# A change to a kernel

A Trainium2 kernel in raw Bass. Each change is traced through the code before it is run; then its result is given, and at the end why.

## The inputs

From the reference program:

~~~python
D_MODEL = 2048
BATCH = 1
SEQ = 1024
DEPTH = 1
HEAD_DIM = 64
MIX_WIDTH = D_MODEL
A_WIDTH = 3 * MIX_WIDTH // 8
A_HEADS = A_WIDTH // HEAD_DIM
DILATED_BRANCHES = ((128, 1), (512, 4), (2048, 16))
BAND_BLOCK = 128
B_WIDTH = MIX_WIDTH // 4
B_HEADS = B_WIDTH // HEAD_DIM
FOX_BLOCK = 128
C_VWIDTH = MIX_WIDTH - A_WIDTH - B_WIDTH
C_HEADS = 4
C_DV = C_VWIDTH // C_HEADS
C_DK = C_DV // 2
C_KWIDTH = C_HEADS * C_DK
GATE_RANK = 16
GATE_TEMP = 16.0
GLA_CHUNK = 64
RMS_EPS = 1e-6
IN_SPLITS = (A_WIDTH, A_WIDTH, A_WIDTH, A_WIDTH,
             B_WIDTH, B_WIDTH, B_WIDTH, B_WIDTH, B_HEADS,
             C_KWIDTH, C_KWIDTH, C_VWIDTH, C_VWIDTH, GATE_RANK)
IN_WIDTH = int(sum(IN_SPLITS))
SPLIT_IDX = [int(i) for i in np.cumsum(IN_SPLITS)[:-1]]
kernel_name = "hymba_style_dilated_fox_gla_hybrid"
_drawn_inputs = setup_inputs
def setup_inputs(seed: int = 0) -> dict:
    key = jax.random.key(seed)
    ks = jax.random.split(key, 13)
    nrm = jax.random.normal
    f32 = jnp.float32
    x = nrm(ks[0], (BATCH, SEQ, D_MODEL), f32)
    norm_g = 1.0 + 0.02 * nrm(ks[1], (DEPTH, D_MODEL), f32)
    w_in = nrm(ks[2], (DEPTH, D_MODEL, IN_WIDTH), f32) * D_MODEL ** -0.5
    a_q_gain = 1.0 + 0.02 * nrm(ks[3], (DEPTH, HEAD_DIM), f32)
    a_k_gain = 1.0 + 0.02 * nrm(ks[4], (DEPTH, HEAD_DIM), f32)
    b_q_gain = 1.0 + 0.02 * nrm(ks[5], (DEPTH, HEAD_DIM), f32)
    b_k_gain = 1.0 + 0.02 * nrm(ks[6], (DEPTH, HEAD_DIM), f32)
    fox_bias = (jnp.linspace(0.0, 6.0, B_HEADS, dtype=f32)[None, :]
                + 0.1 * nrm(ks[7], (DEPTH, B_HEADS), f32))
    gla_gate_up = nrm(ks[8], (DEPTH, GATE_RANK, C_KWIDTH), f32) * GATE_RANK ** -0.5
    gla_gate_bias = 0.1 * nrm(ks[9], (DEPTH, C_KWIDTH), f32)
    gla_out_gain = 1.0 + 0.02 * nrm(ks[10], (DEPTH, C_DV), f32)
    w_out = nrm(ks[11], (DEPTH, MIX_WIDTH, D_MODEL), f32) * MIX_WIDTH ** -0.5
    return {"x": x, "norm_g": norm_g, "w_in": w_in, "a_q_gain": a_q_gain,
            "a_k_gain": a_k_gain, "b_q_gain": b_q_gain, "b_k_gain": b_k_gain,
            "fox_bias": fox_bias, "gla_gate_up": gla_gate_up, "gla_gate_bias": gla_gate_bias,
            "gla_out_gain": gla_out_gain, "w_out": w_out}
def setup_inputs(seed=0):
    import zlib
    import numpy as np
    out = dict(_drawn_inputs(seed))
    spreads = {}
    factors = {'norm_g': 3.716,
     'a_q_gain': 8.0,
     'a_k_gain': 8.0,
     'b_q_gain': 8.0,
     'b_k_gain': 8.0,
     'gla_gate_bias': 3.785,
     'gla_out_gain': 8.0}
    for name, (base, spread) in spreads.items():
        noise = np.random.default_rng([zlib.crc32(name.encode()), seed]).standard_normal(out[name].shape)
        drawn = base * np.exp(spread * noise) if base else spread * noise
        out[name] = __import__('jax').numpy.asarray(drawn.astype(out[name].dtype))
    for name, factor in factors.items():
        out[name] = (out[name] * factor).astype(out[name].dtype)
    return out
~~~

## The kernel

This version passes the check below. Parts that the changes do not touch are left out, as marked.

~~~python
import concourse.bass as bass
from concourse import mybir
from contextlib import ExitStack
P = 128
SEQ = 1024
D_MODEL = 2048
KT = D_MODEL // P
NT = SEQ // P
HALF = 512
HEAD = 64
A_WIDTH = 768
B_WIDTH = 512
# ... lines 13 to 19 left out
A_PAIRS = A_WIDTH // P
B_PAIRS = B_WIDTH // P
# ... lines 22 to 32 left out
HALF_JOBS = 4
AHEAD = HALF_JOBS // 2
# ... lines 35 to 37 left out
PAIR_GROUPS = 4
# ... lines 39 to 44 left out
S_LOOP_B = S_B0 + PAIR_GROUPS
S_LAST_Z = S_LOOP_B + PAIR_GROUPS * (B_PAIRS - 1)
GROUPS = S_LAST_Z + 1
PAIRS = A_PAIRS + B_PAIRS
LAST = PAIRS - 1
Q_OUT = 4 * (GROUPS + AHEAD)
# ... lines 51 to 64 left out
GATE_HI, GATE_LO, GATE_HI_AGAIN, GATE_ROWS = 0, 32, 64, 64 + RANK
GATE_COLS = SEQ + C_K
SLOTS = 8 * PAIR_GROUPS
SLOT_SCORE = [1, 3, 4, 6, 8, 10, 11, 13, 16, 18, 19, 21, 23, 25, 27, 28]
SLOT_SCALE = [s + 1 for s in SLOT_SCORE]
SLOT_TURN = [s + 2 for s in SLOT_SCORE]
SLOT_PRODUCT = [min(s + 2, after) for s, after in zip(SLOT_TURN, SLOT_TURN[1:] + [SLOTS])]
SLOT_VALUES, SLOT_STACK1, SLOT_BOUND, SLOT_GATE, SLOT_SILU, SLOT_GATED = (0, 1), 2, 4, 5, 7, 8
VALUES_OF_FIRST = (3, 4)
LAST_BOUND, LAST_GATE, LAST_SILU = 15, 16, 18
SLOT_SQUARE = (14, 16, 20, 22)
SLOT_ROOT = (18, 24)
SLOT_STACK0 = 26
# ... lines 78 to 87 stand in the diff
    out += [("turn", j) for j in range(ITEMS) if SLOT_TURN[j] == slot]
    out += [("scale", j) for j in range(ITEMS) if SLOT_SCALE[j] == slot]
    out += [("score", j) for j in range(ITEMS) if SLOT_SCORE[j] == slot]
    out += [("stack1", 0)] * (slot == SLOT_STACK1) + [("bound", 0)] * (slot == SLOT_BOUND)
    out += [("gate", 0)] * (slot == SLOT_GATE) + [("silu", 0)] * (slot == SLOT_SILU)
    out += [("gated", 0)] * (slot == SLOT_GATED)
    if last_pair(pair):
        out += [("last bound", 0)] * (slot == LAST_BOUND) + [("last gate", 0)] * (slot == LAST_GATE)
        out += [("last silu", 0)] * (slot == LAST_SILU)
    out += [("sum", m) for m in range(4) if SLOT_SQUARE[m] + 1 == slot]
    out += [("root", i) for i in range(2) if SLOT_ROOT[i] == slot]
    out += [("square", m) for m in range(4) if SLOT_SQUARE[m] == slot]
    out += [("stack0", 0)] * (slot == SLOT_STACK0)
# ... lines 101 to 115 left out
def early_at(slot):
    return [n for n in range(EARLY) if EARLY_SLOT[n] == slot]
def first_pair(pair):
    return isinstance(pair, int) and pair == 0
def last_pair(pair):
    return isinstance(pair, int) and pair == LAST
# ... lines 122 to 125 left out
def build(nc, x, norm_g, w_in, a_q_gain, a_k_gain, b_q_gain, b_k_gain, fox_bias,
# ... lines 127 to 132 left out
    mixed = nc.dram_tensor("mixed_scratch", (D_MODEL, SEQ), F32, kind="Internal").ap()
# ... lines 134 to 136 left out
    with ExitStack() as ctx:
        def sb(name, shape, dt=F32, scope=ctx):
            return scope.enter_context(nc.sbuf_tensor(name, shape, dt))
        def sem(name):
            return ctx.enter_context(nc.semaphore(name))
# ... lines 142 to 150 left out
        act_hi = sb("act_hi", [P, KT, SEQ], F32R)
        act_lo = sb("act_lo", [P, KT, SEQ], F32R)
# ... lines 153 to 219 left out
        raw = sb("raw", [P, 2, SEQ], scope=pairs)
# ... lines 221 to 227 left out
        vz = sb("vz", [P, SEQ], scope=pairs)
        q_st = sb("q_st", [P, 2, SEQ], F32R, scope=pairs)
        gates = ExitStack()
        last_gate = sb("last_gate", [P, SEQ], scope=gates)
        gates.close()
        k_hi = sb("k_hi", [P, 2, SEQ], F32R, scope=pairs)
        k_lo = sb("k_lo", [P, 2, SEQ], F32R, scope=pairs)
        v_st = sb("v_st", [P, 2, NT, P], F32R, scope=pairs)
        prob = sb("prob", [P, 2, SEQ], scope=pairs)
        pt_hi = sb("pt_hi", [P, SEQ], F32R, scope=pairs)
        pt_lo = sb("pt_lo", [P, SEQ], F32R, scope=pairs)
        o_full = sb("o_full", [P, SEQ], scope=pairs)
        pairs.close()
        sq_wide = sq[:, :, :].rearrange("p a b -> p (a b)")
        last = ExitStack()
        _held = sb("held", [P, 2, SEQ], scope=last)
# ... lines 244 to 249 stand in the diff
            sem(n) for n in "consts levels_ready eps_ready gains_in small_in g_in rounded_consts".split())
        x_squared, x_logged, x_rooted, x_normed, x_turned, x_hi_done, x_lo_done = (
            sem(n) for n in "x_squared x_logged x_rooted x_normed x_turned x_hi_done x_lo_done".split())
        dist_chain, ws_hi_done, ws_lo_done, small_done, small_out, small_saved, lf_step, c_done = (
            sem(n) for n in "dist_chain ws_hi_done ws_lo_done small_done small_out small_saved lf_step c_done".split())
        c_saved, k_zeroed = sem("c_saved"), sem("k_zeroed")
        hi_done, lo_done, quarter_done, half_done, evac_done = (
            sem(n) for n in "hi_done lo_done quarter_done half_done evac_done".split())
        q_in, k_in, v_in, z_in, sq_done, sq_lo_done, ssq_done = (
            sem(n) for n in "q_in k_in v_in z_in sq_done sq_lo_done ssq_done ".split())
        normed, qh_done, ql_done, kh_done, k_other_done, kl_done, v_turned, vh_done = (
            sem(n) for n in "normed qh_done ql_done kh_done k_other_done kl_done v_turned vh_done".split())
        vl_done, z_bounded, gate_chain, sigmoid_done, silu_done, ssq_logged, root_done = (
            sem(n) for n in "vl_done z_bounded gate_chain sigmoid_done silu_done ssq_logged root_done".split())
        s_done, masked, exp_done, recip_done, prob_done, t_done, pth_done, ptl_done = (
            sem(n) for n in "s_done masked exp_done recip_done prob_done t_done pth_done ptl_done".split())
        pv_done, o_moved, o_summed, o_done, mixed_saved = (
            sem(n) for n in "pv_done o_moved o_summed o_done mixed_saved".split())
        gla_rank_in, gla_up_in, gla_bias_in, gla_q_in, gla_k_in, gla_v_in, gla_z_in, gla_saved = (
            sem(n) for n in "gla_rank_in gla_up_in gla_bias_in gla_q_in gla_k_in gla_v_in gla_z_in gla_saved".split())
        gla_gate, gla_sum, gla_abs, gla_exp, gla_log, gla_min, gla_a, gla_scan = (
            sem(n) for n in "gla_gate gla_sum gla_abs gla_exp gla_log gla_min gla_a gla_scan".split())
        gla_scaled = sem("gla_scaled")
        gate_zeroed, gate_in, gate_rounded, gate_lows, gate_saved = (
            sem(n) for n in "gate_zeroed gate_in gate_rounded gate_lows gate_saved".split())
        gla_diag, gla_zero, gla_diff, gla_decay, gla_ql, gla_kl, gla_lv, gla_put = (
            sem(n) for n in "gla_diag gla_zero gla_diff gla_decay gla_ql gla_kl gla_lv gla_put".split())
        gla_vt, gla_vcopy, gla_eb, gla_qe, gla_ldiff, gla_le, gla_ke, gla_kt = (
            sem(n) for n in "gla_vt gla_vcopy gla_eb gla_qe gla_ldiff gla_le gla_ke gla_kt".split())
        gla_kcopy, gla_ds, gla_state = (
            sem(n) for n in "gla_kcopy gla_ds gla_state".split())
        gla_o, gla_ocopy, gla_osq, gla_ln, gla_rstd, gla_norm, gla_ot, gla_ez = (
            sem(n) for n in "gla_o gla_ocopy gla_osq gla_ln gla_rstd gla_norm gla_ot gla_ez".split())
        gla_zb, gla_sigmoid, gla_silu, gla_out = (
            sem(n) for n in "gla_zb gla_sigmoid gla_silu gla_out".split())
        mix_hi, mix_lo, out_ready, out_summed, partial_ready, partial_summed = (
            sem(n) for n in "mix_hi mix_lo out_ready out_summed partial_ready partial_summed".split())
        bias_in = [sem("bias_landed0"), sem("bias_landed1")]
        w_in_sem = [sem("w_landed0"), sem("w_landed1")]
# ... lines 289 to 295 stand in the diff
        @block.sync
        def _(sp):
            def load_quarter(s, kq, col):
                sp.wait_ge(lo_done, 4 * (s + AHEAD) + kq - 1)
                load_weights(kq, col)
            def load_weights(kq, col):
                sp.dma_start(w_raw[:, kq % 2, :].rearrange("p (k c) -> p k c", k=4),
                             w_in_k[:, 4 * kq:4 * kq + 4, bass.ds(col, P)]).then_inc(w_in_sem[kq % 2], 16)
            def load_rows(dst, row, n, name):
                sp.dma_start(dst, proj[bass.ds(row, n), :]).then_inc(name, 16)
            def saved(s):
                for th in range(2):
                    sp.wait_ge(proj_saved[th], 16 * (s + 1))
            def load_x(t):
# ... lines 310 to 353 left out
            with sp.Fori(AHEAD, C_ALONE) as s:
                for kq in range(4):
                    load_quarter(s, kq, COL_CQ + s * P)
            def store_head(c):
                sp.wait_ge(gla_out, 2 * (c + 1))
                sp.dma_start(mixed[bass.ds(A_WIDTH + B_WIDTH + c * C_DV, C_DV), :].rearrange("(h p) t -> p h t", p=C_DK),
# ... lines 360 to 409 left out
            def load_gate(pair, row):
                saved(S_LAST_Z if last_pair(pair) else S_LOOP_A + PAIR_GROUPS * pair + 3)
                load_rows(vz[:], row, P, z_in)
            def load_q(pair, base, row):
                sp.wait_ge(qh_done, 2 * pair)
                sp.wait_ge(ql_done, 2 * pair)
                saved_of(pair, 0)
                load_rows(raw[:, 0, :], base + row, P, q_in)
            def load_k(pair, base, stride, row):
                sp.wait_ge(kh_done, 2 * pair)
                sp.wait_ge(k_other_done, 2 * pair)
                sp.wait_ge(kl_done, 2 * pair)
                saved_of(pair, 1)
                load_rows(raw[:, 1, :], base + stride + row, P, k_in)
            def load_values(pair, base, stride, row):
                if not (isinstance(pair, int) and pair < 2):
                    sp.wait_ge(mixed_saved, 16 * (pair - 1))
                saved_of(pair, 2)
                sp.wait_ge(normed, 2 * (pair + 1))
                load_rows(sq_wide, base + 2 * stride + row, P, v_in)
                if base == COL_B:
                    sp.wait_ge(masked, ITEMS * (pair - 1) + NT)
                    load_bias(pair, 0)
            def load_bias(pair, h):
# ... lines 434 to 440 stand in the diff
                    for kq in kqs:
                        load_quarter(group + g, kq, columns[g])
                first = first_pair(pair)
                weights(0, range(2 if first else 0, 3))
                if fox:
                    sp.wait_ge(masked, ITEMS * pair)
                    load_bias(pair, 1)
                if first:
                    load_values(0, 0, A_WIDTH, 0)
                else:
                    load_gate(pair - 1, gate_row)
                weights(0, (3,))
                weights(1, range(3))
                if not first:
                    store_pair(pair - 1)
# ... lines 456 to 462 left out
            def load_out_rows(n, kk, col):
                sp.wait_ge(lo_done, Q_OUT + n - 1)
                slot = (EARLY + kk) % 2 if not isinstance(n, int) else n % 2
                sp.dma_start(w_raw[:, slot, :], w_out_k[:, OUT_ORDER[kk], bass.ds(col, HALF)])\
                    .then_inc(w_in_sem[slot], 16)
            def load_out_quarter(cg, kk):
                load_out_rows(EARLY + KT * (cg - 1) + kk, kk, cg * HALF)
# ... lines 470 to 474 left out
            load_k(0, 0, A_WIDTH, 0)
            for kq in range(2, 4):
                load_quarter(S_FIRST_V, kq, 2 * A_WIDTH)
            for kq in range(2):
                load_quarter(S_LOOP_A, kq, P)
            pair_loads(0, S_LOOP_A, columns_of(0, A_WIDTH, P, 0, A_WIDTH, 0), False, (0, P), A_WIDTH, None)
            with sp.Fori(1, A_PAIRS - 1) as p:
                pair_loads(p, S_LOOP_A + 4 * p, columns_of(0, A_WIDTH, (p + 1) * P, 0, A_WIDTH, p * P), False,
                           (0, (p + 1) * P), A_WIDTH, 3 * A_WIDTH + (p - 1) * P)
            pair_loads(A_PAIRS - 1, S_B0, columns_of(COL_B, B_WIDTH, 0, 0, A_WIDTH, (A_PAIRS - 1) * P), False,
                       (COL_B, 0), B_WIDTH, 3 * A_WIDTH + (A_PAIRS - 2) * P)
            pair_loads(A_PAIRS, S_LOOP_B, columns_of(COL_B, B_WIDTH, P, COL_B, B_WIDTH, 0), True,
                       (COL_B, P), B_WIDTH, 3 * A_WIDTH + (A_PAIRS - 1) * P)
# ... lines 488 to 498 stand in the diff
                sp.dma_start(early_stage(t), x_rows[t * P:(t + 1) * P, 0:HALF]).then_inc(res_in[t], 16)
            def store_partial(t):
                sp.wait_ge(partial_summed, t + 1)
                sp.dma_start(partial[t * P:(t + 1) * P, :], early_stage(t)).then_inc(out_saved[t], 16)
            last_column = COL_B + 3 * B_WIDTH + (B_PAIRS - 1) * P
            for kq in range(3):
                load_quarter(S_LAST_Z, kq, last_column)
            load_gate(LAST - 1, last_column - P)
# ... lines 507 to 531 stand in the diff
                for r, tiles in enumerate(ROUNDS[:-1]):
                    if n == (KT - 1) * (r + 1) + 3:
                        for t in tiles:
                            store_partial(t)
                        for t in ROUNDS[r + 1]:
                            if t >= 4:
                                load_early_residual(t)
            def load_res(cg):
                for t in range(NT):
                    sp.wait_ge(out_saved[t], 16 * cg)
                    sp.dma_start(res[:, t, :], x_rows[t * P:(t + 1) * P, bass.ds(cg * HALF, HALF)])\
                        .then_inc(res_in[t], 16)
            def save_out(cg, t):
                only = isinstance(cg, int) and cg == OUT_CG
                col, src = (0, res_first) if only else (cg * HALF, res)
                sp.wait_ge(out_summed, NT * (cg - 1) + t + 1)
                sp.dma_start(out_rows[t * P:(t + 1) * P, bass.ds(col, HALF)], src[:, t, :]).then_inc(out_saved[t], 16)
            for kk in range(3):
# ... lines 550 to 558 stand in the diff
                load_out_quarter(1, kk)
            load_res(1)
            for kk in range(6, KT):
                load_out_quarter(1, kk)
            with sp.Fori(2, OUT_CG) as cg:
                for kk in range(2):
                    load_out_quarter(cg, kk)
                for t in range(NT):
                    save_out(cg - 1, t)
                for kk in range(2, 6):
                    load_out_quarter(cg, kk)
                load_res(cg)
                for kk in range(6, KT):
                    load_out_quarter(cg, kk)
            load_out_rows(EARLY + KT * (OUT_CG - 1), KT - 1, 0)
            for t in range(NT):
                sp.dma_start(res_first[:, t, :], partial[t * P:(t + 1) * P, :]).then_inc(res_in[t], 16)
            for t in range(NT):
# ... lines 577 to 582 left out
        def _(pool):
# ... lines 584 to 645 left out
            def low_parts(pair, h):
# ... lines 647 to 649 left out
                pool.wait_ge(qh_done, 2 * pair + h + 1)
                pool.tensor_tensor(q_st[other, h, :], raw[own, 0, :], q_st[own, h, :].bitcast(F32),
                                   ALU.subtract).then_inc(ql_done, 1)
                pool.wait_ge(kh_done, 2 * pair + h + 1)
                pool.tensor_tensor(k_lo[own, h, :], raw[own, 1, :], k_hi[own, h, :].bitcast(F32),
                                   ALU.subtract).then_inc(kl_done, 1)
# ... lines 656 to 664 left out
        def _(act):
            def split_hi(s, kq):
                slot = kq % 2
                if kq == 1:
                    act.wait_ge(half_done, 2 * s)
                if kq >= 2:
                    act.wait_ge(quarter_done, 3 * (s + AHEAD) + kq - 1)
                act.wait_ge(w_in_sem[slot], 16 * (2 * (s + AHEAD) + kq // 2 + 1))
                act.activation(w_hi[:, slot, :], w_raw[:, slot, :], ACT.Copy).then_inc(hi_done, 1)
            def split_hi_half(n, kq):
                slot = kq % 2
                if kq == 1 and n > 0:
                    act.wait_ge(half_done, n)
                if kq >= 2:
                    act.wait_ge(quarter_done, 3 * n + kq - 1)
                act.wait_ge(w_in_sem[slot], 16 * (2 * n + kq // 2 + 1))
                act.activation(w_hi[:, slot, :], w_raw[:, slot, :], ACT.Copy).then_inc(hi_done, 1)
            def split_hi_out(cg, kk):
                slot = (EARLY + kk) % 2
# ... lines 684 to 688 left out
                else:
                    act.wait_ge(quarter_done, 3 * (GROUPS + AHEAD) + EARLY - len(ROUNDS) + (KT - 1) * (cg - 1) + kk - 1 + (kk == 0))
                act.wait_ge(w_in_sem[slot], 16 * (2 * (GROUPS + AHEAD) + (KT // 2) * (cg - 1) + (EARLY + kk) // 2 + 1))
                act.activation(w_hi[:, slot, :], w_raw[:, slot, :], ACT.Copy).then_inc(hi_done, 1)
            def split_hi_early(n):
                r, kk = (n - 2) // (KT - 1), (n - 2) % (KT - 1)
                if n == 1:
                    act.wait_ge(half_done, 2 * GROUPS)
                elif kk == KT - 2:
                    act.wait_ge(partial_ready, ROUNDS[r][-1] + 1)
                else:
                    act.wait_ge(quarter_done, 3 * (GROUPS + AHEAD) + (KT - 2) * r + kk + 1)
                act.wait_ge(w_in_sem[n % 2], 16 * (2 * (GROUPS + AHEAD) + n // 2 + 1))
                act.activation(w_hi[:, n % 2, :], w_raw[:, n % 2, :], ACT.Copy).then_inc(hi_done, 1)
            def evac(s, th):
                act.wait_ge(half_done, 2 * s + th + 1)
                act.wait_ge(proj_saved[th], 16 * s)
                act.activation(stage[:, th, :], bank[th][:], ACT.Copy).then_inc(evac_done, 1)
# ... lines 707 to 731 left out
            def turned_hi(t):
                for b in range(4):
                    act.wait_ge(x_turned, 4 * t + b + 1)
                    act.activation(act_hi[:, 4 * b:4 * b + 4, t * P:(t + 1) * P],
                                   turn_banks[b].rearrange("p (k t) -> p k t", k=4), ACT.Copy).then_inc(x_hi_done, 1)
            def evac_half(n):
                act.wait_ge(half_done, n + 1)
                if n >= 2:
                    act.wait_ge(proj_saved[n % 2], 16 * (n // 2))
                act.activation(stage[:, n % 2, :], bank[n % 2][:], ACT.Copy).then_inc(evac_done, 1)
# ... lines 742 to 768 left out
            act.activation(ws_st[:, :, 0:SMALL], ws_raw[:, :, :], ACT.Copy).then_inc(ws_hi_done, 1)
# ... lines 770 to 773 left out
            act.activation(ident_r[:], ident[:], ACT.Copy).then_inc(rounded_consts, 1)
            act.activation(causal_r[:], causal[:], ACT.Copy).then_inc(rounded_consts, 1)
            act.activation(half_ones_r[:], half_ones[:], ACT.Copy).then_inc(rounded_consts, 1)
            act.wait_ge(small_done, 1)
            act.activation(small[:], scores[SMALL_LO:STACK, :], ACT.Copy).then_inc(small_moved, 1)
# ... lines 779 to 796 left out
            act.activation(gate_split.bitcast(F32R), gate_raw, ACT.Copy).then_inc(gate_rounded, 1)
            with act.Fori(AHEAD, C_ALONE) as s:
                group(s, COL_CQ + s * P, lambda slot: None)
            def gla_steps(c, slot):
# ... lines 801 to 814 left out
                if slot == G_TURN_V:
                    for i in range(4):
                        act.wait_ge(gla_vt, 4 * c + i + 1)
                        act.activation(v_rows[:, 2 * i:2 * i + 2, :],
                                       banks[2 + i][:, 0:2 * C_DV].rearrange("p (t v) -> p t v", t=2), ACT.Copy)\
# ... lines 820 to 825 left out
                if slot == G_TURN_K:
                    for i in range(2):
                        act.wait_ge(gla_kt, 2 * c + i + 1)
                        act.activation(k_rows[:, 4 * i:4 * i + 4, :],
                                       banks[6 + i][:, 0:4 * C_DK].rearrange("p (t d) -> p t d", t=4), ACT.Copy)\
# ... lines 831 to 838 left out
                if slot == G_OUT:
                    for i in range(4):
                        act.wait_ge(gla_o, 4 * c + i + 1)
                        act.activation(o_rows[:, 2 * i:2 * i + 2, :],
                                       banks[2 + i][:, 0:2 * C_DV].rearrange("p (t v) -> p t v", t=2), ACT.Copy)\
# ... lines 844 to 861 left out
            def square(pair, m):
                if m % 2 == 0:
                    act.wait_ge((q_in, k_in)[m // 2], 16 * (pair + 1))
                if m < 2 and not (isinstance(pair, int) and pair < 2):
                    act.wait_ge(silu_done, pair - 1)
                    act.wait_ge(mixed_saved, 16 * (pair - 1))
# ... lines 868 to 871 left out
                src = raw[:, m // 2, (m % 2) * HALF:(m % 2 + 1) * HALF]
# ... lines 873 to 881 left out
            def stack(pair, h):
# ... lines 883 to 886 left out
                act.activation(q_st[own, h, :], raw[own, 0, :], ACT.Copy).then_inc(qh_done, 1)
                act.activation(k_hi[own, h, :], raw[own, 1, :], ACT.Copy).then_inc(kh_done, 1)
            def values(pair, b):
                act.wait_ge(pv_done, ITEMS * pair)
                act.wait_ge(v_turned, 2 * pair + b + 1)
                act.activation(v_st[:, :, 4 * b:4 * b + 4, 0:HEAD],
                               side[:].rearrange("p (t h c) -> p h t c", t=4, h=2), ACT.Copy).then_inc(vh_done, 1)
            def gate(pair):
                to = last_gate[:] if last_pair(pair) else sq_wide
# ... lines 896 to 906 left out
            def turn(pair, j):
# ... lines 908 to 910 left out
                act.activation(pt_hi[:, 0:n], turned[:, 0:n], ACT.Copy).then_inc(pth_done, 1)
            def product(pair, j):
                if j % 4 == 3:
# ... lines 914 to 916 left out
                    if u == 0 and not first_pair(pair):
                        act.wait_ge(o_done, pair)
                    act.wait_ge(pv_done, ITEMS * pair + j + 1)
                    act.activation(o_full[own, cols], pv[other, :], ACT.Copy).then_inc(o_moved, 1)
            def steps_at(pair, slot, has_next=True):
                for name, j in steps_of(pair, slot):
                    if name == "values":
                        values(pair, j)
                    elif name == "product":
                        product(pair, j)
                    elif name == "turn":
                        turn(pair, j)
                    elif name == "score":
                        score(pair, j)
                    elif name == "stack1":
                        stack(pair, 1)
                    elif name == "gate" and not first_pair(pair):
                        gate(pair - 1)
                    elif name == "last gate":
                        gate(LAST)
                    elif name == "square" and has_next:
                        square(pair + 1, j)
                    elif name == "sum" and has_next:
                        log_sum(pair + 1, j)
                    elif name == "root" and has_next:
                        root(pair + 1, j)
                    elif name == "stack0" and has_next:
                        stack(pair + 1, 0)
            def first_steps(slot):
                for name, j in first_steps_of(slot):
                    if name == "sum":
                        log_sum(0, j)
                    elif name == "root":
                        root(0, j)
                    elif name == "square":
                        square(0, j)
                    elif name == "stack0":
# ... lines 954 to 959 left out
            def last_body():
                def steps(slot):
                    steps_at(LAST, slot, False)
                    for kk in range(KT - 1):
                        if MIX_SLOT[kk] == slot:
                            mix_hi_part(kk)
                group(S_LAST_Z, COL_B + 3 * B_WIDTH + (B_PAIRS - 1) * P, steps)
                for slot in range(8, SLOTS + 1):
                    last_pair_slot(slot, lambda: steps(slot))
            def last_pair_slot(slot, steps):
                ahead = [n + 1 for n in early_at(slot)]
                for n in ahead[:1]:
                    split_next(n)
                steps()
                for n in ahead[1:]:
                    split_next(n)
            def split_next(n):
                if n < EARLY:
                    split_hi_early(n)
# ... lines 979 to 991 stand in the diff
            pair_body(A_PAIRS - 1, S_B0, columns_of(COL_B, B_WIDTH, 0, 0, A_WIDTH, (A_PAIRS - 1) * P))
            with act.Fori(0, B_PAIRS - 1) as p:
                pair_body(A_PAIRS + p, S_LOOP_B + 4 * p, columns_of(COL_B, B_WIDTH, (p + 1) * P, COL_B, B_WIDTH, p * P))
# ... lines 995 to 1001 stand in the diff
                    split_hi_out(*((cg, kk + 1) if kk < KT - 1 else (cg + 1, 0)))
        @block.vector
        def _(dve):
            def split_lo(s, kq):
                slot = kq % 2
                dve.wait_ge(hi_done, 4 * (s + AHEAD) + kq + 1)
                dve.tensor_tensor(w_lo[:, slot, :], w_raw[:, slot, :], w_hi[:, slot, :].bitcast(F32), ALU.subtract)\
                    .then_inc(lo_done, 1)
            def group(s, steps):
                for slot in range(8):
                    if slot % 2 == 0:
                        split_lo(s, slot // 2 + 1)
                    steps(slot)
            def split_lo_half(n, kq):
                dve.wait_ge(hi_done, 4 * n + kq + 1)
                dve.tensor_tensor(w_lo[:, kq % 2, :], w_raw[:, kq % 2, :], w_hi[:, kq % 2, :].bitcast(F32), ALU.subtract)\
# ... lines 1018 to 1025 left out
            def turned_lo(t):
                for b in range(4):
                    dve.wait_ge(x_hi_done, 4 * t + b + 1)
                    at = (slice(None), slice(4 * b, 4 * b + 4), slice(t * P, (t + 1) * P))
                    dve.tensor_tensor(act_lo[at], turn_banks[b].rearrange("p (k t) -> p k t", k=4),
                                      act_hi[at].bitcast(F32), ALU.subtract).then_inc(x_lo_done, 1)
# ... lines 1032 to 1053 left out
            dve.tensor_tensor(ws_st[:, :, SMALL_LO:STACK], ws_raw[:, :, :], ws_st[:, :, 0:SMALL].bitcast(F32),
                              ALU.subtract).then_inc(ws_lo_done, 1)
# ... lines 1056 to 1082 left out
            def forget(slot):
# ... lines 1084 to 1086 left out
                if slot == 4:
                    dve.wait_ge(lf_step, 4)
                    dve.scalar_tensor_tensor(out=lf_min, in0=lf_min, scalar=0.0, in1=lf_abs, op0=ALU.min,
                                             op1=ALU.subtract).then_inc(lf_step, 1)
# ... lines 1091 to 1102 left out
            for rows, cols in ((slice(GATE_HI_AGAIN, GATE_ROWS), slice(0, SEQ)),
                               (slice(GATE_LO, GATE_LO + RANK), slice(SEQ, GATE_COLS))):
                dve.tensor_tensor(gate_split[rows, cols].bitcast(F32R), gate_raw[rows, cols], gate_split[rows, cols],
                                  ALU.subtract).then_inc(gate_lows, 1)
            with dve.Fori(AHEAD, C_ALONE) as s:
# ... lines 1108 to 1112 left out
            def gla_steps(c, slot):
# ... lines 1114 to 1131 left out
                for l in range(LEVELS):
                    if slot == G_LEVEL[l]:
# ... lines 1134 to 1139 left out
                        dve.tensor_tensor(ev[:, :, 1, :], bv[:, :, 1, :], edge, ALU.subtract).then_inc(gla_diff, 1)
                        dve.tensor_tensor(ev[:, :, 0, :], edge, bv[:, :, 0, :], ALU.subtract).then_inc(gla_diff, 1)
# ... lines 1142 to 1149 left out
                if slot == G_CARRY - 1:
                    dve.wait_ge(gla_kl, LEVELS * (c + 1) - 1)
                    bt = g_b[:].rearrange("p (t q) -> p t q", t=NT)
                    dve.tensor_tensor(g_t[:, 1, :].rearrange("p (t q) -> p t q", t=NT),
                                          bt[:, :, P - 1:P].broadcast_to([C_DK, NT, P]), bt, ALU.subtract)\
# ... lines 1155 to 1202 left out
            def square(pair, m):
                dve.wait_ge(sq_done, 2 * (4 * pair + m + 1))
                dve.tensor_tensor(sq_lo[:, m % 2, :], sq[:, m % 2, :], sq_hi[:].bitcast(F32),
                                  ALU.subtract).then_inc(sq_lo_done, 1)
            def norm(pair, i, kind):
                dve.wait_ge(root_done, 2 * pair + i + 1)
                dve.scalar_tensor_tensor(out=raw[:, i, :], in0=raw[:, i, :], scalar=gains[:, 2 * kind + i:2 * kind + i + 1],
                                         in1=sq_wide, op0=ALU.mult, op1=ALU.mult).then_inc(normed, 1)
            def stack(pair, h):
# ... lines 1212 to 1215 left out
                dve.tensor_copy(k_hi[other, h, :], raw[own, 1, :]).then_inc(k_other_done, 1)
            def values(pair, b):
                dve.wait_ge(vh_done, 2 * pair + b + 1)
                at = v_st[:, :, 4 * b:4 * b + 4, :]
                dve.tensor_tensor(at[:, :, :, HEAD:P], side[:].rearrange("p (t h c) -> p h t c", t=4, h=2),
                                  at[:, :, :, 0:HEAD].bitcast(F32), ALU.subtract).then_inc(vl_done, 1)
            def bound(pair):
                dve.wait_ge(z_in, 16 * (pair + 1))
                if last_pair(pair):
                    dve.wait_ge(s_done, ITEMS * pair + NT)
                    dve.tensor_scalar(last_gate[:], vz[:], LOWEST, None, ALU.max).then_inc(z_bounded, 1)
                else:
                    dve.wait_ge(v_turned, 2 * (pair + 2))
                    dve.tensor_scalar(sq_wide, vz[:], LOWEST, None, ALU.max).then_inc(z_bounded, 1)
            def silu(pair):
                dve.wait_ge(sigmoid_done, pair + 1)
                dve.tensor_tensor(vz[:], vz[:], last_gate[:] if last_pair(pair) else sq_wide, ALU.mult).then_inc(silu_done, 1)
            def gated(pair, rows, cols, halves):
                dve.wait_ge(silu_done, pair + 1)
                dve.wait_ge(o_summed, 4 * pair + halves)
                dve.tensor_tensor(vz[rows, cols], o_full[rows, cols], vz[rows, cols], ALU.mult).then_inc(o_done, 1)
# ... lines 1237 to 1258 left out
            def turn(pair, j):
                n = (j % NT + 1) * P
                dve.wait_ge(pth_done, ITEMS * pair + j + 1)
                dve.tensor_tensor(pt_lo[:, 0:n], turned[:, 0:n], pt_hi[:, 0:n].bitcast(F32), ALU.subtract)\
                    .then_inc(ptl_done, 1)
            def product(pair, j):
                if j % 4 == 3:
# ... lines 1266 to 1269 left out
                    if last_pair(pair) and h == 1:
                        gated(pair, own, cols, u + 1)
            def steps_at(pair, kind, slot, next_kind):
                for name, j in steps_of(pair, slot):
                    if name == "values":
                        values(pair, j)
                    elif name == "product":
                        product(pair, j)
                    elif name == "turn":
                        turn(pair, j)
                    elif name == "scale":
                        scale(pair, j)
                    elif name == "score":
                        score(pair, j, kind)
                    elif name == "stack1":
                        stack(pair, 1)
                    elif name == "bound" and not first_pair(pair):
                        bound(pair - 1)
                    elif name == "silu" and not first_pair(pair):
                        silu(pair - 1)
                    elif name == "gated" and not first_pair(pair):
                        gated(pair - 1, slice(0, P), slice(0, SEQ), 4)
                    elif name == "last bound":
                        bound(LAST)
                    elif name == "last silu":
                        silu(LAST)
                        gated(LAST, slice(0, HEAD), slice(0, SEQ), 2)
                    elif name == "root" and next_kind is not None:
                        norm(pair + 1, j, next_kind)
                    elif name == "square" and next_kind is not None:
                        square(pair + 1, j)
                    elif name == "stack0" and next_kind is not None:
                        stack(pair + 1, 0)
            def first_steps(slot):
                for name, j in first_steps_of(slot):
                    if name == "root":
                        norm(0, j, 0)
                    elif name == "square":
                        square(0, j)
                    elif name == "stack0":
# ... lines 1310 to 1315 left out
            def last_body():
                def steps(slot):
                    steps_at(LAST, 1, slot, None)
                    for kk in range(KT - 1):
                        if MIX_SLOT[kk] == slot:
                            mix_lo_part(kk)
                group(S_LAST_Z, steps)
# ... lines 1323 to 1331 left out
            def split_next(n):
                if n % (KT - 1) == 0 and n > 0:
                    early_sums(n // (KT - 1) - 1)
                split_lo_out(n + 1)
            def split_lo_out(n):
                slot = n % 2
                dve.wait_ge(hi_done, Q_OUT + n + 1)
                dve.tensor_tensor(w_lo[:, slot, :], w_raw[:, slot, :], w_hi[:, slot, :].bitcast(F32),
                                  ALU.subtract).then_inc(lo_done, 1)
            def early_sums(r):
                for i, t in enumerate(ROUNDS[r]):
                    dve.wait_ge(res_in[t], 16)
                    dve.wait_ge(partial_ready, t + 1)
                    dve.tensor_tensor(early_stage(t), early_banks[i], early_stage(t), ALU.add)\
# ... lines 1346 to 1353 stand in the diff
            pair_body(A_PAIRS - 1, 0, S_B0, 1)
            with dve.Fori(0, B_PAIRS - 1) as p:
                pair_body(A_PAIRS + p, 1, S_LOOP_B + 4 * p, 1)
            last_body()
            early_sums(len(ROUNDS) - 1)
            def add_residual(cg):
                for t in range(NT):
                    dve.wait_ge(res_in[t], 16 * (cg + 1))
                    dve.wait_ge(out_ready, NT * (cg - 1) + t + 1)
                    to = (res_first if isinstance(cg, int) and cg == OUT_CG else res)[:, t, :]
                    dve.tensor_tensor(to, banks[t], to, ALU.add).then_inc(out_summed, 1)
            def split_lo_group(cg, kk):
                slot = (EARLY + kk) % 2
                dve.wait_ge(hi_done, Q_OUT + EARLY + KT * (cg - 1) + kk + 1)
                dve.tensor_tensor(w_lo[:, slot, :], w_raw[:, slot, :], w_hi[:, slot, :].bitcast(F32),
# ... lines 1369 to 1375 stand in the diff
                for kk in range(KT):
                    split_lo_group(*((cg, kk + 1) if kk < KT - 1 else (cg + 1, 0)))
                add_residual(cg)
            add_residual(OUT_CG)
        @block.tensor
        def _(pe):
            def half_quarter(s, kq, th):
                if th == 0:
                    pe.wait_ge(lo_done, 4 * (s + AHEAD) + kq + 1)
                if kq == 0:
                    pe.wait_ge(evac_done, 2 * s + th - 1)
                mm = quarter(bank[th][:], kq, th)
                if kq == 3:
                    mm.then_inc(half_done, 1)
                elif th == 1:
                    mm.then_inc(quarter_done, 1)
            def quarter(acc, kq, th):
                at = slice(th * HALF, (th + 1) * HALF)
                for k in range(4):
                    hi, lo = (w[:, kq % 2, k * P:(k + 1) * P] for w in (w_hi, w_lo))
                    xh, xl = (a[:, 4 * kq + k, at] for a in (act_hi, act_lo))
# ... lines 1397 to 1401 left out
            def half_job(n, kq):
# ... lines 1403 to 1407 left out
                quarter(bank[n % 2][:], kq, n // 2).then_inc(half_done if kq == 3 else quarter_done, 1)
# ... lines 1409 to 1413 left out
            def small_columns(th):
# ... lines 1415 to 1417 left out
                for k in range(KT):
                    pe.matmul(scores[0:STACK, at], ws_st[:, k, :], act_hi[:, k, at], start=(k == 0), stop=False)
                    mm = pe.matmul(scores[0:STACK, at], ws_st[:, k, :], act_lo[:, k, at], start=False, stop=(k == KT - 1))
# ... lines 1421 to 1446 left out
            with pe.Fori(AHEAD, C_ALONE) as s:
# ... lines 1448 to 1544 left out
            def score(pair, j, kind):
                h, i = j // NT, j % NT
                n = (i + 1) * P
                if i == 0:
                    pe.wait_ge(ql_done, 2 * pair + h + 1)
                    pe.wait_ge(kl_done, 2 * pair + h + 1)
                    pe.wait_ge(k_other_done, 2 * pair + h + 1)
# ... lines 1552 to 1583 left out
            def steps_at(pair, kind, slot, has_next):
                for name, j in steps_of(pair, slot):
                    if name == "values":
                        values(pair, j)
                    elif name == "product":
                        product(pair, j)
                    elif name == "turn":
                        turn(pair, j)
                    elif name == "score":
                        score(pair, j, kind)
                    elif name == "sum" and has_next:
# ... lines 1595 to 1599 left out
            def last_body():
                group(S_LAST_Z, lambda slot: steps_at(LAST, 1, slot, False))
                for slot in range(8, SLOTS + 1):
                    steps_at(LAST, 1, slot, False)
                    for n in early_at(slot):
                        early_quarter(n)
            def early_quarter(n):
                r, kk = n // (KT - 1), n % (KT - 1)
                k = OUT_ORDER[kk]
                pe.wait_ge(lo_done, Q_OUT + n + 1)
                pe.wait_ge(mix_lo, kk + 1)
                for i, t in enumerate(ROUNDS[r]):
                    if kk == 0:
                        pe.wait_ge(evac_done, 2 * GROUPS)
                        pe.wait_ge(vl_done, 2 * PAIRS)
                        if r > 0:
                            pe.wait_ge(partial_summed, ROUNDS[r - 1][i] + 1)
                    hi, lo = (a[:, k, t * P:(t + 1) * P] for a in (act_hi, act_lo))
# ... lines 1618 to 1622 left out
                if kk < KT - 2:
                    mm.then_inc(quarter_done, 1)
# ... lines 1625 to 1636 left out
            def out_quarter(cg, kk, only=False):
                at_end = kk == KT - 1
                slot = EARLY % 2 if only else (EARLY + kk) % 2
                k = OUT_ORDER[kk]
                pe.wait_ge(lo_done, Q_OUT + EARLY + KT * (cg - 1) + (0 if only else kk) + 1)
                if at_end:
                    pe.wait_ge(mix_lo, KT)
                for t in range(NT):
                    if kk == 0 and isinstance(cg, int):
                        pe.wait_ge(o_summed, 4 * PAIRS)
                        pe.wait_ge(partial_summed, NT)
                    elif kk == 0 or only:
                        pe.wait_ge(out_summed, NT * (cg - 2) + t + 1)
                    hi, lo = (a[:, k, t * P:(t + 1) * P] for a in (act_hi, act_lo))
# ... lines 1651 to 1655 left out
                if not at_end:
                    mm.then_inc(quarter_done, 1)
# ... lines 1658 to 1680 left out
~~~

## The check

Each version is built for the chip and then run in the instruction-level simulator with its race detector on. The run must end, and the outputs must be finite and agree with the reference within bounds. A version can fail by a data race, a semaphore race, a deadlock, NaN or inf, wrong values, a read of memory that it has not written, or a refusal by the build. The simulator fills memory that was never written with NaN and refuses most reads of bytes that still belong to an earlier tile.

## Change 1, to the kernel above

~~~diff
--- before.py
+++ after.py
@@ -78,10 +78,12 @@
 FIRST_SQUARE, FIRST_ROOT, FIRST_STACK0 = (1, 2, 4, 5), (3, 6), 7
 ROUNDS = ((0, 1, 2), (3, 4, 5), (6, 7))
 EARLY = len(ROUNDS) * (KT - 1)
-EARLY_SLOT = [8 + n if n < KT - 1 else 23 + (n - KT + 1) // 3 for n in range(EARLY)]
-MIX_SLOT = [6 + (kk * 6) // 5 for kk in range(KT - 1)]
-MIX_AFTER = [max(0, (kk * 12 - 14) // 10) for kk in range(KT - 1)]
-OUT_ORDER = [k for k in range(KT) if k not in (LAST - 1, LAST)] + [LAST - 1, LAST]
+EARLY_SLOT = [8 + (n * 5) // 9 for n in range(EARLY)]
+MIX_SLOT = [4, 4, 5, 6, 6, 7, 8, 9, 9, 10, 10, 11, 12, 12, 13]
+OUT_ORDER = list(range(LAST - 1)) + [LAST + 1, LAST + 2, LAST - 1] + list(range(LAST + 3, KT)) + [LAST]
+KK_GATED = OUT_ORDER.index(LAST - 1)
+MIX_LOADS = [k for k in range(0, KT, 2) if k != LAST - 1]
+MIX_BUFS = 4
 def steps_of(pair, slot):
     out = [("values", b) for b in range(2) if (VALUES_OF_FIRST if first_pair(pair) else SLOT_VALUES)[b] == slot]
     out += [("product", j) for j in range(ITEMS) if SLOT_PRODUCT[j] == slot]
@@ -244,6 +246,8 @@
         res = sb("res", [P, NT, HALF], scope=last)
         res_first = sb("res_first", [P, NT, HALF], scope=last)
         last.close()
+        def mix_row(k):
+            return vz[:] if k in (LAST - 1, LAST) else act_lo[:, k, :].bitcast(F32)
         def early_stage(t):
             return (stage, sq)[t // 2 % 2][:, t % 2, :]
         consts, levels_ready, eps_ready, gains_in, small_in, g_in, rounded_consts = (
@@ -289,7 +293,7 @@
         x_in = [sem(f"x_landed{b}") for b in range(X_BUFS)]
         ws_zeroed, small_moved = sem("ws_zeroed"), sem("small_moved")
         proj_saved = [sem("proj_saved0"), sem("proj_saved1")]
-        mix_in = [sem("mix_landed0"), sem("mix_landed1")]
+        mix_in = [sem(f"mix_landed{i}") for i in range(MIX_BUFS)]
         res_in = [sem(f"res_landed{t}") for t in range(NT)]
         out_saved = [sem(f"out_saved{t}") for t in range(NT)]
         block = ctx.enter_context(nc.Block())
@@ -434,7 +438,7 @@
                 sp.dma_start(logit_bias[:, h, :], decay[bass.ds(2 * (pair - A_PAIRS) + h, 1), :]
                              .broadcast_to([P, SEQ])).then_inc(bias_in[h], 16)
             def store_pair(pair):
-                sp.wait_ge(o_done, LAST + 3 if last_pair(pair) else pair + 1)
+                sp.wait_ge(o_done, pair + 1)
                 sp.dma_start(mixed[bass.ds(pair * P, P), :], vz[:]).then_inc(mixed_saved, 16)
             def pair_loads(pair, group, columns, fox, next_base, next_stride, gate_row):
                 def weights(g, kqs):
@@ -488,11 +492,16 @@
             with sp.Fori(1, B_PAIRS - 1) as p:
                 pair_loads(A_PAIRS + p, S_LOOP_B + 4 * p, columns_of(COL_B, B_WIDTH, (p + 1) * P, COL_B, B_WIDTH, p * P), True,
                            (COL_B, (p + 1) * P), B_WIDTH, COL_B + 3 * B_WIDTH + (p - 1) * P)
-            def load_mixed(kk):
-                if kk >= 2:
-                    sp.wait_ge(mix_lo, kk - 1)
-                sp.dma_start(raw[:, kk % 2, :], mixed[OUT_ORDER[kk] * P:(OUT_ORDER[kk] + 1) * P, :])\
-                    .then_inc(mix_in[kk % 2], 16)
+            def load_mixed(i):
+                k = MIX_LOADS[i]
+                if i >= MIX_BUFS:
+                    sp.wait_ge(mix_hi, 2 * (i - MIX_BUFS) + 2)
+                if k < 12:
+                    sp.wait_ge(quarter_done, 3 * (S_LAST_Z + AHEAD) + k // 4 + 1)
+                else:
+                    sp.wait_ge(half_done, 2 * GROUPS)
+                sp.dma_start(act_lo[:, k:k + 2, :].bitcast(F32), mixed[k * P:(k + 2) * P, :].rearrange("(k p) t -> p k t", p=P))\
+                    .then_inc(mix_in[i % MIX_BUFS], 16)
             def load_early_residual(t):
                 if t >= 4:
                     sp.wait_ge(out_saved[t - 4], 16)
@@ -507,25 +516,23 @@
             sp.wait_ge(masked, ITEMS * LAST)
             load_bias(LAST, 1)
             load_quarter(S_LAST_Z, 3, last_column)
-            for split in (ql_done, qh_done, kh_done, k_other_done, kl_done):
-                sp.wait_ge(split, 2 * PAIRS)
             sp.wait_ge(gla_saved, 16 * C_HEADS)
+            sp.wait_ge(mixed_saved, 16 * (LAST - 1))
             load_mixed(0)
             load_mixed(1)
-            for n in range(2):
-                load_out_rows(n, n, 0)
+            load_out_rows(0, 0, 0)
             load_mixed(2)
+            load_mixed(3)
+            load_out_rows(1, 1, 0)
+            load_mixed(4)
+            load_mixed(5)
+            load_mixed(6)
             for n in range(2, EARLY):
-                if n == 3:
-                    store_pair(LAST - 1)
                 load_out_rows(n, n % (KT - 1), 0)
-                if n == 5:
-                    sp.wait_ge(mixed_saved, 16 * LAST)
+                if n == 6:
+                    sp.wait_ge(mix_lo, KK_GATED + 1)
                     load_gate(LAST, last_column)
-                for kk in range(3, KT - 1):
-                    if MIX_AFTER[kk] == n:
-                        load_mixed(kk)
-                if n == 6:
+                if n == 7:
                     sp.wait_ge(silu_done, LAST)
                     for t in range(4):
                         load_early_residual(t)
@@ -550,9 +557,6 @@
                 load_out_quarter(1, kk)
             for t in ROUNDS[-1]:
                 store_partial(t)
-            store_pair(LAST)
-            sp.wait_ge(mixed_saved, 16 * PAIRS)
-            load_mixed(KT - 1)
             for t in range(NT):
                 sp.wait_ge(out_saved[t], 16)
             for kk in range(3, 6):
@@ -979,13 +983,16 @@
                 else:
                     split_hi_out(1, 0)
             def mix_hi_part(kk):
-                act.wait_ge(mix_in[kk % 2], 16 * (kk // 2 + 1))
-                kq = OUT_ORDER[kk] // 4
-                if kq < 3:
-                    act.wait_ge(quarter_done, 3 * (S_LAST_Z + AHEAD) + kq + 1)
+                k = OUT_ORDER[kk]
+                if k == LAST - 1:
+                    act.wait_ge(o_done, LAST)
+                    act.wait_ge(quarter_done, 3 * (S_LAST_Z + AHEAD) + k // 4 + 1)
+                elif k == LAST:
+                    act.wait_ge(o_done, LAST + 3)
                 else:
-                    act.wait_ge(half_done, 2 * GROUPS)
-                act.activation(act_hi[:, OUT_ORDER[kk], :], raw[:, kk % 2, :], ACT.Copy).then_inc(mix_hi, 1)
+                    i = MIX_LOADS.index(k // 2 * 2)
+                    act.wait_ge(mix_in[i % MIX_BUFS], 16 * (i // MIX_BUFS + 1))
+                act.activation(act_hi[:, k, :], mix_row(k), ACT.Copy).then_inc(mix_hi, 1)
             pair_body(0, S_LOOP_A, columns_of(0, A_WIDTH, P, 0, A_WIDTH, 0))
             with act.Fori(1, A_PAIRS - 1) as p:
                 pair_body(p, S_LOOP_A + 4 * p, columns_of(0, A_WIDTH, (p + 1) * P, 0, A_WIDTH, p * P))
@@ -995,7 +1002,7 @@
             last_body()
             for kk in range(KT):
                 split_hi_out(*((1, kk + 1) if kk < KT - 1 else (2, 0)))
-                if kk == 6:
+                if kk == 2:
                     mix_hi_part(KT - 1)
             with act.Fori(2, OUT_CG) as cg:
                 for kk in range(KT):
@@ -1346,8 +1353,9 @@
                         .then_inc(partial_summed, 1)
             def mix_lo_part(kk):
                 dve.wait_ge(mix_hi, kk + 1)
-                dve.tensor_tensor(act_lo[:, OUT_ORDER[kk], :], raw[:, kk % 2, :],
-                                      act_hi[:, OUT_ORDER[kk], :].bitcast(F32), ALU.subtract).then_inc(mix_lo, 1)
+                k = OUT_ORDER[kk]
+                dve.tensor_tensor(act_lo[:, k, :], mix_row(k), act_hi[:, k, :].bitcast(F32), ALU.subtract)\
+                    .then_inc(mix_lo, 1)
             pair_body(0, 0, S_LOOP_A, 0)
             with dve.Fori(1, A_PAIRS - 1) as p:
                 pair_body(p, 0, S_LOOP_A + 4 * p, 0)
@@ -1369,7 +1377,7 @@
                                   ALU.subtract).then_inc(lo_done, 1)
             for kk in range(KT):
                 split_lo_group(*((1, kk + 1) if kk < KT - 1 else (2, 0)))
-                if kk == 6:
+                if kk == 2:
                     mix_lo_part(KT - 1)
             add_residual(1)
             with dve.Fori(2, OUT_CG) as cg:
~~~

### Trace

1. Diff, in order.
 - Constants: `EARLY_SLOT`, `MIX_SLOT`, `OUT_ORDER` new; `KK_GATED`, `MIX_LOADS`, `MIX_BUFS` added; `MIX_AFTER` gone.
 - `mix_row(k)`: `vz` for k 8 and 9, else `act_lo[:, k, :]`.
 - `mix_in`: four semaphores instead of two.
 - `store_pair`: only `pair + 1`.
 - `load_mixed(i)`: two rows per DMA, into `act_lo`.
 - Sync tail: split waits, `store_pair(LAST - 1)`, `store_pair(LAST)` and two `mixed_saved` waits removed; `load_gate(LAST)` behind `mix_lo`; residual loads at n == 7.
 - `mix_hi_part`, `mix_lo_part`: new sources and waits; part 15 runs at kk == 2.

2. Constants. LAST = 9, KT = 16. `OUT_ORDER` = 0..7, 10, 11, 8, 12, 13, 14, 15, 9: sixteen distinct rows, `KK_GATED` = 10. `MIX_LOADS` = [0, 2, 4, 6, 10, 12, 14]; every `k // 2 * 2` looked up is in it, since 8 and 9 branch away. `MIX_SLOT` has 15 entries. `EARLY_SLOT` runs from 8 (n=0) to 8 + 220//9 = 32 (n=44), and the loops cover slots 8 to 32 inclusive.

3. Does the DMA into `act_lo` overwrite rows still being multiplied? Quarter kq reads rows 4kq..4kq+3, and `quarter_done` rises at th == 1. Loads k=0,2 wait for base+1, k=4,6 for base+2, k=10 for base+3, and k=12,14 for `half_done` 2*GROUPS. Each covers both halves. `act_hi` of the same rows is freed by the same wait, carried through `mix_in`.

4. Can a later increment satisfy an earlier `mix_in` wait? Load 4 reuses semaphore 0 and waits `mix_hi` >= 2, meaning kk 0 and 1 (both readers of load 0) are finished. Load 5 waits for 4 and load 6 for 6, covering loads 1 and 2. Both targets, 16 then 32, are full DMA counts, as the Trainium skill on DMA requires. No mixing.

5. In-place subtract. DVE waits `mix_hi` kk+1, so ACT has read the row; output and first input are the same addresses. The skill's overlap warning concerns 2x_2P; `tensor_tensor` has no such mode, and with exact overlap each element is read before its own write. Both inputs span all partitions in SBUF. PE waits `mix_lo` kk+1.

6. Data in DRAM. Rows 0..7 need pairs 0..7 stored; eight stores come from `pair_loads` (the last at pair 8), giving 128 = `16 * (LAST - 1)`. Rows 10..15 need `gla_saved`, still awaited. Rows 8 and 9 are no longer stored, but no printed reader wants them from DRAM. Remaining `mixed_saved` targets for pair 9 are 128.

7. Row 8 from `vz`. `o_done` gives one per pair, so 9 means pair 8 is gated (DVE slot 8); ACT reads at slot 10. `quarter_done` base+3 frees `act_hi[8]`. `load_gate(LAST)` overwrites `vz` only after `mix_lo` 11, which follows both reads. The deleted wait on the pair 8 store has gone with that store.

8. Row 9. Pair 9 adds one `gated` over the first rows plus two in `product` with h == 1: 9 + 3 = 12 = LAST + 3. Row 9 of `act_hi` was last read in a quarter already awaited. PE uses it only at kk 15, after `mix_lo` 16.

9. Deadlock at the start? Sync: loads 0, 1 need PE slot 1; w_out row 0 needs `lo_done` Q_OUT-1 (DVE slot 2); loads 2, 3 need PE slot 3; row 1 needs Q_OUT (DVE slot 4); load 4 needs ACT slot 4 and PE slot 5; load 5 needs ACT slot 6 and PE slot 7; load 6 needs ACT slot 7. ACT first wants load 0 at slot 4, load 2 at slot 6, load 3 at slot 8, load 4 at slot 9, load 5 at slot 11, load 6 at slot 12. Row 2 is split only at slot 8. Every producer lies earlier.

10. Sync stops at n=6 for `mix_lo` 11. Row 6 has been issued (it needed row 4's lo, DVE slot 9). ACT slot 10 splits rows 5 and 6, with mix parts 9 and 10 between. Nothing through slot 10 needs row 7. No cycle. The DVE's interleaving of two splits in a slot is left out; ACT's `ahead[:1]`, steps, `ahead[1:]` is printed, and the earlier schedule already put three in a slot.

11. PE demand: slot 8 takes kk 0,1 (lo at slot 4); slot 11 takes kk 6,7 (lo at 8,9); slot 13 takes 9,10 (lo at 10); slot 15 takes 13,14 (lo at 12,13). Round 1 begins at n=15, slot 16, where `early_sums(0)` needs residuals issued at n=7. Residuals into `stage` follow `saved(S_LAST_Z)` inside `load_gate(LAST)` at n=6; those into `sq` follow `silu_done` 9. Rounds at n=18 and n=33 supply t 4..7 before slots 24 and 32 end.

12. Removed split waits protected `raw`; no DMA now writes `raw` there. Does `load_res(1)` still find the pair buffers free? It waits for all `out_saved`, hence `early_sums(2)`, which follows `last_body` on DVE and PE's final partials. That frees `q_st` and the rest, but not `vz`, which part 15 still reads.

13. Is `res` placed over `vz`? `load_out_quarter(1, 5)` waits `lo_done` Q_OUT+EARLY+4, reached by row (1, 3), issued just before `mix_lo_part(15)` on DVE. So nothing orders part 15 before `load_res(1)`. With `_held` over `raw` (8 KiB), `res` would cover the next 16 KiB of the scope and `res_first` 16 KiB more. `vz` lies after lines 221 to 227, left out. If those hold 16 KiB or more, `vz` escapes `res`. The names without a printed allocation include `logit_bias` (8 KiB), `sq` and `sq_lo` (4 KiB each) and `sq_hi` (2 KiB), 18 KiB together, though their place is unseen. A hit in `res_first` would be harmless: its load comes after column groups whose PE work waits for `mix_lo` 16. The printed lines do not establish a clash.

14. Semaphores grow by two. Forecast: every counted chain closes, so a pass is expected. The riskiest access is the late read of `vz` by part 15 beside `load_res(1)`; its value is closed by `act.wait_ge(o_done, LAST + 3)`, while its separation from `res` rests on unseen placement. A data race is the alternative.

Verdict before the run: it passes the check (chance of passing: 73 in 100).

### Result

The version failed with a data race.

~~~text
RaceCondition: Single-core race (core 0)
WRITE(res) without proper synchronization with prior op READ(vz) which is DVE instruction #1534, but this WRITE is only synchronized with DVE instructions through #1533. The current op is SDMA packets on HWDGE queue of SP (qSPDynamicHW) engines 0,1,2,3,4,5,6,7,8,9,10,11,12,13,14,15 (#434 on engine 0).
Prior Instruction I-6734 : DVE TensorTensor wait:S[mix_hi]>=16 out=[dt.float32r@act_lo_set+9216:[[16384, 128], [1, 1024]]] in=[dt.float32@vz_set:[[1024, 128], [1, 1024]], dt.float32@act_hi_set+9216:[[16384, 128], [1, 1024]]] op=AluOpType.subtract  update:S[mix_lo]++1
Current Instruction I-1273 :  SP DMACopy wait:S[out_saved2]>=16 out=[dt.float32@res_set+1024:[[4096, 128], [1, 512]]] in=[dt.float32@in_x_dram_set+524800:[[2048, 128], [1, 512]]] queue=qSPDynamicHW mode=Copy oob_is_err=True cce_op=AluOpType.bypass single_packet=False ant_dge_precooked=True  update:S[res_landed2]+=16
~~~

## Trying a fix

Step 13 found this missing order. The write to `res` at +1024 is t = 2 of `load_res(1)`; DVE #1534, behind `mix_hi` >= 16, is part 15 reading `vz`. `load_res(1)` needs a wait for `mix_lo` 16, which also follows ACT's read.

~~~diff
--- before.py
+++ after.py
@@ -562,4 +562,5 @@
             for kk in range(3, 6):
                 load_out_quarter(1, kk)
+            sp.wait_ge(mix_lo, KT)
             load_res(1)
             for kk in range(6, KT):
~~~

`mix_lo` reaches 16 only when DVE's last read of `vz` completes, so every tile of `load_res(1)` and all later `res` and `res_first` writes follow it. Part 15 needs weights only through row (1, 3), already issued by `load_out_quarter(1, 3)`, so no cycle forms. No space or increment count changes. The remaining risk is a later fault, such as wrong values from the new row order, that the race hid; it looks small. Chance of passing: 91 in 100.

The patched version passed the check.

The pass confirms that this wait closes the reported race and that no second fault hid behind it; the patched version was not run on a chip. It is a cure. SP gives up only the overlap of `load_res(1)`, and of what it issues next, with part 15. Tiles 0 and 1 wait too, though the message names only a later one. No other printed place needs the same mend.

## Why change 1 failed

Bytes of a closed scope that a later scope reuses need something, such as a wait or an explicit drain, that orders their last reader before another instruction writes them. Before the change, `store_pair(LAST)` and `sp.wait_ge(mixed_saved, 16 * PAIRS)` ended the last use of `vz`, and the late part read `raw`, which `_held` likely shields. A chip has the same hole: the Trainium skill's overview calls unsynchronized access to one memory a real hazard. That outcome was not run.

The trace in hindsight. Step 12 found the hole ("but not `vz`, which part 15 still reads") and step 13 counted it exactly: "nothing orders part 15 before `load_res(1)`". Step 13 then let a guessed 18 KiB of unseen buffers suggest that `vz` lies beyond `res`. The message shows `vz` meeting the t = 2 slice, bytes 4096 to 6143 of `res` in each partition.

Printed signs pointed that way. `_held` has exactly the shape of `raw`, and the change moved the late read off `raw`. Step 6 holds on the removed stores: the deleted `mixed_saved` wait ordered the stores' own accesses, their reads of `vz` and their writes of `mixed`. Keeping it would not have covered part 15's read, which the change newly placed on `vz`.

Step 14's "every counted chain closes" sits badly with step 13. The patched version passes with one wait added, so nothing else in the change failed the check.

To carry over. When a change moves a late read to another buffer of a closed scope, check that some wait orders that read before any write of a later scope to the same bytes, whether or not a wait was dropped. An ordering gap once found is not closed by guessing at the placement.
